# A change to a kernel

A Trainium2 kernel in raw Bass. Each change is traced through the code before it is run; then its result is given, and at the end why.

## The inputs

From the reference program:

~~~python
D_MODEL = 1024
BATCH = 1
SEQ = 512
DEPTH = 2
MEM_LEN = 256
HEAD_DIM = 64
N_SB_HEADS = 12
N_MEM_HEADS = 4
DIL_GROUPS = ((128, 1), (512, 4), (2048, 16))
HEADS_PER_GROUP = 4
N_DIL_HEADS = HEADS_PER_GROUP * len(DIL_GROUPS)
SB_WIDTH = N_SB_HEADS * HEAD_DIM
MEM_WIDTH = N_MEM_HEADS * HEAD_DIM
DIL_WIDTH = N_DIL_HEADS * HEAD_DIM
D_FF = 2816
CONV_WIDTH = 3
Q_BLOCK = 128
N_A_LAYERS = DEPTH // 2
N_B_LAYERS = DEPTH - N_A_LAYERS
EPS = 1e-6
ALIBI_MAX_BIAS = 8.0
kernel_name = "yoco_stickbreaking_dilated_hybrid"
_drawn_inputs = setup_inputs
def setup_inputs(seed: int = 0) -> dict:
    key = jax.random.key(seed)
    ks = jax.random.split(key, 24)
    def w(k, shape, fan_in):
        return jax.random.normal(k, shape, jnp.float32) * fan_in ** -0.5
    def gain(k, shape):
        return 1.0 + 0.02 * jax.random.normal(k, shape, jnp.float32)
    na, nb = N_A_LAYERS, N_B_LAYERS
    return {
        'x': jax.random.normal(ks[0], (BATCH, SEQ, D_MODEL), jnp.float32),
        'mem': jax.random.normal(ks[1], (BATCH, MEM_LEN, D_MODEL), jnp.float32),
        'a_norm_attn': gain(ks[2], (na, D_MODEL)),
        'a_w_in': w(ks[3], (na, D_MODEL, 3 * SB_WIDTH + MEM_WIDTH), D_MODEL),
        'a_w_out': w(ks[4], (na, SB_WIDTH + MEM_WIDTH, D_MODEL), SB_WIDTH + MEM_WIDTH),
        'a_norm_mem': gain(ks[5], (na, D_MODEL)),
        'a_w_mem_kv': w(ks[6], (na, D_MODEL, 2 * MEM_WIDTH), D_MODEL),
        'a_norm_ffn': gain(ks[7], (na, D_MODEL)),
        'a_ffn_up': w(ks[8], (na, D_MODEL, 2 * D_FF), D_MODEL),
        'a_ffn_conv': w(ks[9], (na, CONV_WIDTH, 2 * D_FF), CONV_WIDTH),
        'a_ffn_down': w(ks[10], (na, D_FF, D_MODEL), D_FF),
        'kv_norm': gain(ks[11], (D_MODEL,)),
        'w_kv_shared': w(ks[12], (D_MODEL, 2 * DIL_WIDTH), D_MODEL),
        'b_norm_attn': gain(ks[13], (nb, D_MODEL)),
        'b_w_in': w(ks[14], (nb, D_MODEL, DIL_WIDTH + MEM_WIDTH), D_MODEL),
        'b_w_out': w(ks[15], (nb, DIL_WIDTH + MEM_WIDTH, D_MODEL), DIL_WIDTH + MEM_WIDTH),
        'b_norm_mem': gain(ks[16], (nb, D_MODEL)),
        'b_w_mem_kv': w(ks[17], (nb, D_MODEL, 2 * MEM_WIDTH), D_MODEL),
        'b_norm_ffn': gain(ks[18], (nb, D_MODEL)),
        'b_ffn_up': w(ks[19], (nb, D_MODEL, 2 * D_FF), D_MODEL),
        'b_ffn_conv': w(ks[20], (nb, CONV_WIDTH, 2 * D_FF), CONV_WIDTH),
        'b_ffn_down': w(ks[21], (nb, D_FF, D_MODEL), D_FF),
        'final_norm': gain(ks[22], (D_MODEL,)),
    }
def setup_inputs(seed=0):
    import zlib
    import numpy as np
    out = dict(_drawn_inputs(seed))
    spreads = {}
    factors = {'a_norm_attn': 3.927,
     'a_norm_mem': 8.0,
     'a_norm_ffn': 3.849,
     'kv_norm': 8.0,
     'b_norm_attn': 8.0,
     'b_norm_mem': 8.0,
     'b_norm_ffn': 4.824,
     'final_norm': 2.828}
    for name, (base, spread) in spreads.items():
        noise = np.random.default_rng([zlib.crc32(name.encode()), seed]).standard_normal(out[name].shape)
        drawn = base * np.exp(spread * noise) if base else spread * noise
        out[name] = __import__('jax').numpy.asarray(drawn.astype(out[name].dtype))
    for name, factor in factors.items():
        out[name] = (out[name] * factor).astype(out[name].dtype)
    return out
~~~

## The kernel

This version passes the check below. Parts that the changes do not touch are left out, as marked.

~~~python
from contextlib import ExitStack
import numpy as np
import concourse.bass as bass
from concourse import mybir
F32 = mybir.dt.float32
F32R = mybir.dt.float32r
ALU = mybir.AluOpType
ACT = mybir.ActivationFunctionType
AX_X = mybir.AxisListType.X
P = 128
T = 512
D = 1024
KT = D // P
TT = T // P
M = 256
# ... lines 16 to 18 left out
FF = 2816
FT = FF // P
# ... lines 21 to 24 left out
RAW = 3
# ... lines 26 to 29 left out
N_QMA = 8
# ... lines 31 to 42 left out
C_ALL = 1664
C_R = 5 * P
CS_FROM = C_ID
G_A, G_MA, G_FA, G_KV, G_B, G_MB, G_FB = range(7)
# ... lines 47 to 65 left out
def build(nc, x, mem, a_norm_attn, a_w_in, a_w_out, a_norm_mem, a_w_mem_kv, a_norm_ffn, a_ffn_up, a_ffn_conv,
# ... lines 67 to 69 left out
    with ctx:
        def sb(name, shape, dt=F32):
            return ctx.enter_context(nc.sbuf_tensor(name, shape, dt))
        def sem(name):
            return ctx.enter_context(nc.semaphore(name))
        cs = sb("cs", [P, C_ALL - CS_FROM])
        cr = sb("cr", [P, C_R], F32R)
        hT = sb("hT", [P, KT, T])
        y_hi = sb("y_hi", [P, KT, T], F32R)
        y_lo = sb("y_lo", [P, KT, T], F32R)
# ... lines 80 to 85 left out
        gains = sb("gains", [P, 56])
        conv = sb("conv", [P, 6 * 44])
        rT = sb("rT", [P, T])
        ss = sb("ss", [P, T])
        sq = sb("sq", [P, 2, T])
        st = sb("st", [P, 208])
        banks = [ctx.enter_context(nc.psum_tensor(f"bank{i}", [P, T], F32)) for i in range(8)]
        mem_s = [banks[2], banks[3]]
        TR = banks[7]
        OB = banks[6]
        ZB = (banks[2], banks[3], banks[4], banks[5], banks[7])
        vv_gap = ar[:, 12288:15360].rearrange("p (n x d) -> p n x d", n=4 * TT, x=3)[:, :, 1, :]
        cst_nat = hT[:, 6:8, :].rearrange("p k t -> p (k t)")[:, 0:C_R]
        ident = cs[:, C_ID - CS_FROM:C_ID - CS_FROM + P]
        nones = cs[:, C_NONE - CS_FROM:C_NONE - CS_FROM + P]
        nst_r, ntri_r, mask_r, ident_r, nones_r = (cr[:, c:c + P] for c in (C_NST, C_NTRI, C_MASK, C_ID, C_NONE))
        def gain(norm, k):
            return gains[:, norm * 8 + k:norm * 8 + k + 1]
        oT_hi = ar[:, 0:4096].rearrange("p (k t) -> p k t", k=KT)
        oT_lo = ar[:, 4096:8192].rearrange("p (k t) -> p k t", k=KT)
        ym = ar[:, 0:8192].rearrange("p (l s k t) -> p l s k t", l=2, s=2, k=KT)
# ... lines 107 to 119 left out
        act_hi = ar[:, 0:11264].rearrange("p (k t) -> p k t", k=FT)
        act_lo = ar[:, 11264:22528].rearrange("p (k t) -> p k t", k=FT)
        wx_hi = ar[:, 0:4096].rearrange("p (i d) -> p i d", i=DX)
        wx_lo = ar[:, 4096:8192].rearrange("p (i d) -> p i d", i=DX)
        km = [t[:, 0:1024].rearrange("p (s f t) -> p s f t", s=2, f=2) for t in (am, bm)]
# ... lines 125 to 131 stand in the diff
        ze = af[:, 1024:2048].rearrange("p (b t) -> p b t", b=2)
        spf = af[:, 2048:3072].rearrange("p (b t) -> p b t", b=2)
        wf = af[:, 3072:4096].rearrange("p (b t) -> p b t", b=2)
        pm = af[:, 2048:3072]
        gv = ss[:, 3 * P:4 * P]
        cw_nat = rT
        cw2_nat = ss
        scB = af[:, 0:3840]
        biasB = af[:, 3840:4096]
        qkfs = [qkf, sq[:, 0, :]]
        vTs = [vT, sq[:, 1, :]]
        qms, pmTs = [qm, qmB], [pmT, pmTB]
        own0 = st[:, 24:40].rearrange("p (x h i) -> p x h i", x=2, h=2)
        nmax = st[:, 40:64].rearrange("p (g h r) -> p g h r", g=3, h=2)
        den = st[:, 64:88].rearrange("p (g h r) -> p g h r", g=3, h=2)
        coef = st[:, 88:112].rearrange("p (g h r) -> p g h r", g=3, h=2)
        nmin = st[:, 112:120].rearrange("p (h r) -> p h r", h=2)
        total = st[:, 120:128].rearrange("p (h r) -> p h r", h=2)
        coef0x = st[:, 128:160].rearrange("p (i h r) -> p i h r", i=4, h=2)
        coef0 = st[:, 160:168].rearrange("p (i h) -> p i h", i=4)
        smax = st[:, 168:172]
        ub = af[:, 0:1024].rearrange("p (b t) -> p b t", b=2)
        cb = af[:, 1024:2048].rearrange("p (b t) -> p b t", b=2)
        sg = af[:, 2048:2560]
        prod = af[:, 2560:3072]
        sqn = sq[:, 0, :]
# ... lines 158 to 164 stand in the diff
        evicted = sem("evicted")
        cr_ready, tab_tr, tab_ready = sem("cr_ready"), sem("tab_tr"), sem("tab_ready")
        m_sq, m_var, m_exp, m_norm, m_tr, ym_hi, ym_lo = (sem(n) for n in ("m_sq", "m_var", "m_exp", "m_norm", "m_tr", "ym_hi", "ym_lo"))
        x_tr, h_ready, yhi, ylo, sq_done, ss_add = (sem(n) for n in ("x_tr", "h_ready", "yhi", "ylo", "sq_done", "ss_add"))
        ss_done, r_guess, r_ready = sem("ss_done"), sem("r_guess"), sem("r_ready")
        act_self, dve_self = sem("act_self"), sem("dve_self")
        kq_f, kq_hi, kq_lo = sem("kq_f"), sem("kq_hi"), sem("kq_lo")
        km_hi = sem("km_hi")
        vt_ready, vt_tr, v_hi, v_lo = sem("vt_ready"), sem("vt_tr"), sem("v_hi"), sem("v_lo")
        vv_zero = sem("vv_zero")
        ms_done, mmx, mexp, mpn, mt_done, mpt_hi, mpt_lo, mav, mo_hi, mo_ev = (sem(n) for n in (
            "ms_done", "mmx", "mexp", "mpn", "mt_done", "mpt_hi", "mpt_lo", "mav", "mo_hi", "mo_ev"))
        z_done, ln_done, sp_max, sp_acc, sp_hi, sp_lo, cum_done, w_exp, wt_hi, wt_lo, av_done, o_hi, o_ev = (sem(n) for n in (
            "z_done", "ln_done", "sp_max", "sp_acc", "sp_hi", "sp_lo", "cum_done", "w_exp", "wt_hi", "wt_lo", "av_done",
            "o_hi", "o_ev"))
        f_done = sem("f_done")
        tap_done, conv_half, conv_done, silu_done, prod_done, act_hi_done, act_lo_done, down_done = (sem(n) for n in (
            "tap_done", "conv_half", "conv_done", "silu_done", "prod_done", "act_hi_done", "act_lo_done", "down_done"))
        sc_done, bmax, bexp, co_gather, co_diff, co_exp, co_spread, co_back, scaled, bt_done, pt_hi, pt_lo, bav = (
            sem(n) for n in ("sc_done", "bmax", "bexp", "co_gather", "co_diff", "co_exp", "co_spread", "co_back",
                             "scaled", "bt_done", "pt_hi", "pt_lo", "bav"))
        o_mm, o_sum = sem("o_mm"), sem("o_sum")
        oa_mm, oa_sum = sem("oa_mm"), sem("oa_sum")
        ld_gf, h_tr, h_moved = sem("ld_gf"), sem("h_tr"), sem("h_moved")
        fin_mm, fin_x, fin_var, fin_sq, fin_guess, fin_out, stored = (sem(n) for n in (
# ... lines 190 to 266 left out
        def nb(jj, s):
            return N_ATB + B_TILES.index((jj, s))
# ... lines 269 to 279 left out
            return [(n - N_ATA) // 3 for n in finished(before) if (n - N_ATA) % 3 == 2]
        def pair_v_bank(j):
            return banks[(N_ATA + 3 * j + 2) % 2][:].rearrange("p (k f) -> p k f", k=TT)
        def mem_value(n):
            return 2 * (n // 4) + n % 4 - 2
# ... lines 285 to 291 stand in the diff
        fin_s = st[:, 0:8]
        fin_v0 = st[:, 8:12]
        fin_v = st[:, 12:16]
        fin_l = st[:, 16:20]
        fin_r = st[:, 20:24]
        fin_t = st[:, 24:28]
        fin_u = st[:, 28:32]
        def half(hf):
            return slice(T * hf, T * (hf + 1))
        def y_wait(e, k):
            return Y0[e] + (Y_B.index(("y", k)) if e == 2 else k) + 1
        def ykv_wait(k):
            return Y0[2] + Y_B.index(("kv", k)) + 1
# ... lines 305 to 320 left out
        def tile_source(n):
            if n < N_QMA:
                return cols((a_w_mem_kv, b_w_mem_kv)[n // 4][0], P * (n % 4))
            if n < N_ATA:
                return cols(a_w_in[0], 3 * SBW + P * (n - N_QMA))
# ... lines 326 to 335 left out
                j = B_ORDER[j]
                return (cols(w_kv_shared, P * j), cols(b_w_in[0], P * j), cols(w_kv_shared, SBW + P * j))[s]
            u, e = divmod(n - N_OUTB, KT // 2)
            return b_w_out[0].rearrange("(k u p) f -> u p k f", u=2, p=P)[u][:, :, 2 * P * e:2 * P * (e + 1)]
# ... lines 340 to 354 stand in the diff
                dst = raw[:, m % RAW, :]
                if len(src.shape) == 3:
                    dst = dst.rearrange("p (k f) -> p k f", k=src.shape[1])
                sp.dma_start(dst, src).then_inc(raw_full[m % RAW], 16)
            def ffn_loads(n_up, n_dn, w_up, w_dn):
# ... lines 360 to 363 left out
                with sp.Fori(0, 7) as i:
# ... lines 365 to 369 left out
                if n_dn == N_DNA:
                    with sp.Fori(0, 3) as i:
                        for j in range(6):
                            load(i * 6 + (n_dn + 4 + j), n_dn + 4 + j, w_dn[bass.ds(i * 6 * P + P * (4 + j), P), :])
                else:
                    sp.wait_ge(act_lo_done, FT + 1)
                    sp.dma_start(g_fin, final_norm.partition_broadcast(P)).then_inc(ld_gf, 16)
                    for j in range(4, FT):
                        load(n_dn + j, n_dn + j, w_dn[P * j:P * (j + 1), :])
                        if 6 <= j:
                            sp.wait_ge(h_tr, KT)
                            h_move(j - 6)
            def h_move(n):
                b, c = divmod(n, 4)
                sp.dma_start(h_nat[32 * c:32 * (c + 1), :, :].rearrange("p t (k b q) -> p (t k) b q", k=KT, b=4)[:, :, b, :],
# ... lines 385 to 391 stand in the diff
                load(n, n, tile_source(n))
            ffn_loads(N_UPB, N_DNB, b_ffn_up[0], b_ffn_down[0])
            for t in range(TT):
                for hf in range(2):
                    sp.wait_ge(fin_out, 2 * t + hf + 1)
                    sp.dma_start(out[0, P * t:P * (t + 1), half(hf)], x_nat[:, t, half(hf)]).then_inc(stored, 16)
            sp.wait_ge(stored, 16 * 2 * TT)
        @block.gpsimd
        def _(pool):
            def squares(e):
                for k in range(KT):
                    c = 8 * e + k
                    pool.wait_ge(sq_done, c + 1)
                    if c:
                        pool.wait_ge(ss_add, c)
# ... lines 407 to 412 left out
                    else:
                        ins = nc.gpsimd.tensor_tensor(ss[:], ss[:], sq[:, k % 2, :], ALU.add)
                    ins.then_inc(ss_add, 1)
# ... lines 416 to 418 left out
            for t in range(U + 4):
                if t >= 4:
# ... lines 421 to 425 left out
                    nc.gpsimd.tensor_scalar(ww[:, u % 2, 0, 0:n], wf[:, u % 2, 0:n], 1.0, 0.0,
                                            ALU.mult, ALU.add).then_inc(wt_hi, 1)
                if 1 <= t <= U:
# ... lines 429 to 446 left out
                    nc.gpsimd.tensor_scalar(spb[:, 0, o:o + n], f, 1.0, 0.0, ALU.mult, ALU.add).then_inc(sp_hi, 1)
# ... lines 448 to 451 left out
        def _(act):
            def link(ins):
                selfcount["act"] += 1
                ins.then_inc(act_self, 1)
                act.wait_ge(act_self, selfcount["act"])
            def ring(n, m=None, turn=0):
                m = n if m is None else m
                act.wait_ge(raw_full[m % RAW], turn * 32 + 16 * (m // RAW + 1))
                if m >= SPLIT:
                    act.wait_ge(tile_done, n - (SPLIT - 1))
                nc.scalar.activation(w_hi[:, m % SPLIT, :], raw[:, m % RAW, :], ACT.Copy).then_inc(hi_done, 1)
            def absorb(e, k):
                c = 8 * e + k
                act.wait_ge(h_ready, c + 1)
                g = (G_A, G_FA, G_B, G_FB)[e]
                nc.scalar.activation(y_hi[:, k, :], hT[:, k, :], ACT.Copy, scale=gain(g, k)).then_inc(yhi, 1)
# ... lines 468 to 473 stand in the diff
                nc.scalar.activation(rT[:], newt, ACT.Exp, scale=-0.5).then_inc(r_guess, 1)
            def v_high(iv, dst, src):
                act.wait_ge(vt_tr, iv + 1)
                nc.scalar.activation(dst, src, ACT.Copy).then_inc(v_hi, 1)
# ... lines 478 to 503 stand in the diff
            for n in range(8):
                l, f = divmod(n, 4)
                ring(n + 2)
                if f < 2:
# ... lines 508 to 514 stand in the diff
                    act.wait_ge(mt_done, i)
                for qt in range(TT):
                    nc.scalar.activation(pm[:, M * qt:M * (qt + 1)], banks[2 + qt // 2][:, M * (qt % 2):M * (qt % 2) + M],
                                         ACT.Exp, bias=st[:, 8 + qt:9 + qt],
                                         accum_out=st[:, 12 + qt:13 + qt]).then_inc(mexp, 1)
            def mem_pt_high(i):
# ... lines 521 to 523 left out
                for kt in range(2):
                    nc.scalar.activation(pmTs[i // MH][:, 0, kt, :], banks[4 + kt][:], ACT.Copy).then_inc(mpt_hi, 1)
            def mem_o_high(i):
# ... lines 527 to 529 left out
                nc.scalar.activation(oT_hi[r:r + DH, 6 + m // 2, :], OB[0:DH, :], ACT.Copy).then_inc(mo_hi, 1)
# ... lines 531 to 541 left out
            def fill_events(fill):
                for n in finished(fill):
                    j, s = divmod(n - N_ATA, 3)
                    ring(n + 2)
                    if s < 2:
# ... lines 547 to 554 stand in the diff
            qk_high(1, qm[:, 0, 1, :])
            for g in range(6):
                mem_slot(0, g)
                for j in v_due(MEM_FILL, g):
                    pair_v_high(j)
                fill_events(MEM_FILL[g])
            def out_event_a(q, k):
                u, x = divmod(q, KT)
                if k == OUT_KS_A[u][-1]:
                    if x % 2:
                        ring(N_OUTA + q // 2 + 2)
                    if u:
                        absorb(1, x)
            for t in range(U + 5):
# ... lines 569 to 590 left out
                if t >= 5 and (t - 5) % UP == UP - 1:
                    j = (t - 5) // UP
                    act.wait_ge(av_done, t - 4)
                    nc.scalar.activation(oT_hi[:, j, :], OB[:], ACT.Copy).then_inc(o_hi, 1)
            for q, k in OUT_REST:
                out_event_a(q, k)
            def ffn(l, n_up, n_dn):
                def tile(c, n, m, turn, f):
                    if not (isinstance(n, int) and n == n_up):
                        ring(n + 2, m + 2, turn)
                    act.wait_ge(evicted, n + 1 - 22 * l)
                    nc.scalar.activation(cb[:, m % 2, :], ub[:, m % 2, :], ACT.Copy, scale=f).then_inc(tap_done, 1)
                def pair(q, n, m, turn, fa, fg):
# ... lines 604 to 610 left out
                    nc.scalar.activation(act_hi[:, q - FT * l, :] if isinstance(q, int) else
                                         act_hi[:, bass.ds(q - FT * l, 1), :], prod, ACT.Copy).then_inc(act_hi_done, 1)
# ... lines 613 to 633 left out
                if l == 0:
# ... lines 635 to 638 left out
                    for what, k in Y_B:
                        if what == "y":
                            absorb(2, k)
                        else:
                            nc.scalar.activation(ykv_hi[:, k, :], hT[:, k, :], ACT.Copy,
                                                 scale=gain(G_KV, k)).then_inc(yhi, 1)
# ... lines 645 to 667 left out
            def scores(jj):
                g = jj % 3
                for hp in range(2):
                    act.wait_ge(bmax, 2 * jj + hp + 1)
                    for i, (o, w) in enumerate(score_blocks(g, hp)):
                        a, b = (own0[:, 0, hp], own0[:, 1, hp]) if g == 0 else (nmax[:, g, hp], den[:, g, hp])
                        nc.scalar.activation(scB[:, o:o + w], scB[:, o:o + w], ACT.Exp, bias=a[:, i:i + 1],
                                             accum_out=b[:, i:i + 1]).then_inc(bexp, 1)
            def ratios(jp):
                act.wait_ge(co_diff, jp + 1)
                nc.scalar.activation(st[:, 88:112], st[:, 88:112], ACT.Exp).then_inc(co_exp, 1)
            def batch_high(jp, b):
# ... lines 680 to 684 left out
                nc.scalar.activation(pT[pt_buffer(jp, b)][0][:, 0:n], banks[2 + b % 4][:, 0:n], ACT.Copy).then_inc(pt_hi, 1)
            def output_high(jp, b):
                if BATCHES[b][3]:
                    hi, lo, src, hd = out_views(jp, b)
                    act.wait_ge(bav, 8 * jp + b + 1)
                    nc.scalar.activation(hi, src, ACT.Copy).then_inc(o_hi, 1)
# ... lines 691 to 702 left out
            for t in range(TT):
                for hf in range(2):
                    act.wait_ge(fin_x, 2 * t + hf + 1)
                    nc.scalar.activation(sq[:, hf, :], x_nat[:, t, half(hf)], ACT.Square,
                                         accum_out=fin_s[:, 2 * t + hf:2 * t + hf + 1]).then_inc(fin_sq, 1)
# ... lines 708 to 711 left out
                nc.scalar.activation(fin_r[:, t:t + 1], fin_l[:, t:t + 1], ACT.Exp, scale=-0.5).then_inc(fin_guess, 1)
        @block.vector
        def _(dve):
            def link(ins):
                selfcount["dve"] += 1
                ins.then_inc(dve_self, 1)
                dve.wait_ge(dve_self, selfcount["dve"])
            def ring(n, m=None):
                m = n if m is None else m
                dve.wait_ge(hi_done, n + 1)
                nc.vector.tensor_tensor(w_lo[:, m % SPLIT, :], raw[:, m % RAW, :], w_hi[:, m % SPLIT, :].bitcast(F32),
                                        ALU.subtract).then_inc(lo_done, 1)
            def absorb_low(e, k):
                g = (G_A, G_FA, G_B, G_FB)[e]
                dve.wait_ge(yhi, y_wait(e, k))
                nc.vector.scalar_tensor_tensor(out=y_lo[:, k, :], in0=hT[:, k, :], scalar=gain(g, k),
                                               in1=y_hi[:, k, :].bitcast(F32), op0=ALU.mult,
                                               op1=ALU.subtract).then_inc(ylo, 1)
            def rms(e):
# ... lines 731 to 733 left out
                link(nc.vector.tensor_tensor(sqn, sqn, newt, ALU.mult))
                link(nc.vector.tensor_scalar(sqn, sqn, -0.5, 1.5, ALU.mult, ALU.add))
                ins = nc.vector.tensor_tensor(rT[:], rT[:], sqn, ALU.mult)
                ins.then_inc(r_ready, 1)
                dve.wait_ge(r_ready, e + 1)
            def v_low(iv, dst, hi, src):
                dve.wait_ge(v_hi, iv + 1)
                nc.vector.tensor_tensor(dst, src, hi.bitcast(F32), ALU.subtract).then_inc(v_lo, 1)
            nc.vector.memset(st[:, 200:201], EPS).then_inc(dve_self, 1)
            selfcount["dve"] += 1
            dve.wait_ge(m_sq, 2)
            link(nc.vector.tensor_scalar(st[:, 4:6], st[:, 0:2], 1.0 / D, EPS, ALU.mult, ALU.add))
            nc.vector.memset(st[:, 201:202], 0.0).then_inc(m_var, 1)
            dve.wait_ge(m_exp, 1)
            link(nc.vector.tensor_tensor(st[:, 0:2], st[:, 6:8], st[:, 6:8], ALU.mult))
            link(nc.vector.tensor_tensor(st[:, 0:2], st[:, 0:2], st[:, 4:6], ALU.mult))
            link(nc.vector.tensor_scalar(st[:, 0:2], st[:, 0:2], -0.5, 1.5, ALU.mult, ALU.add))
            link(nc.vector.tensor_tensor(st[:, 6:8], st[:, 6:8], st[:, 0:2], ALU.mult))
            for t in range(2):
# ... lines 753 to 775 stand in the diff
                if f >= 2:
                    dve.wait_ge(tile_done, n + 1)
                    if f == 3 or l == 1:
                        dve.wait_ge(vt_tr, 2 * l + f - 2)
                    nc.vector.tensor_copy(m_vT, banks[n % 2][:, 0:M]).then_inc(evicted, 1)
                else:
                    dve.wait_ge(km_hi, 2 * l + f + 1)
                    nc.vector.tensor_tensor(km[l][:, 1, f, :], banks[n % 2][:, 0:M], km[l][:, 0, f, :].bitcast(F32),
                                            ALU.subtract).then_inc(evicted, 1)
            for n in range(8):
                if n:
                    x_tile(n)
                ring(n + 2)
                mem_tile(n)
# ... lines 790 to 798 stand in the diff
                    dve.wait_ge(kq_lo, i)
                nc.vector.scalar_tensor_tensor(out=by_tile(qkfs[l]), in0=tokens(banks[n % 2][:], residues), scalar=scale,
                                               in1=tokens(rT[:], residues), op0=ALU.mult,
                                               op1=ALU.mult).then_inc(evicted, 1)
                dve.wait_ge(evicted, ev_count(n))
                nc.vector.engine_nop().then_inc(kq_f, 1)
            def qk_low(i, dst, hi, l=0):
                dve.wait_ge(kq_hi, i + 1)
                nc.vector.tensor_tensor(dst, qkfs[l], hi.bitcast(F32), ALU.subtract).then_inc(kq_lo, 1)
            def v_float(iv, n, l=0, residues=False):
                dve.wait_ge(tile_done, n + 1)
                dve.wait_ge(vt_tr, iv)
                nc.vector.tensor_tensor(by_tile(vTs[l]), tokens(banks[n % 2][:], residues), tokens(rT[:], residues),
                                        ALU.mult).then_inc(evicted, 1)
            def mem_slot(l, g):
                if g >= 2:
# ... lines 815 to 818 left out
                    nc.vector.tensor_tensor(oT_lo[r:r + DH, 6 + m // 2, :], OB[0:DH, :],
                                            oT_hi[r:r + DH, 6 + m // 2, :].bitcast(F32), ALU.subtract).then_inc(mo_ev, 1)
                if 1 <= g <= MH:
                    i = MH * l + g - 1
                    for kt in range(2):
                        dve.wait_ge(mpt_hi, 2 * i + kt + 1)
                        nc.vector.tensor_tensor(pmTs[l][:, 1, kt, :], banks[4 + kt][:], pmTs[l][:, 0, kt, :].bitcast(F32),
                                                ALU.subtract).then_inc(mpt_lo, 1)
                if g < MH:
# ... lines 828 to 834 left out
                    link(nc.vector.reciprocal(st[:, 16:20], st[:, 12:16]))
                    for qt in range(TT):
                        ins = nc.vector.tensor_scalar(pm[:, M * qt:M * (qt + 1)], pm[:, M * qt:M * (qt + 1)],
                                                      st[:, 16 + qt:17 + qt], None, ALU.mult)
                    ins.then_inc(mpn, 1)
            def pair_v_low(j):
                v_low(4 + j, vv_heads(j, 1), vv_heads(j, 0), by_head(pair_v_bank(j)))
                dve.wait_ge(v_lo, 4 + j + 1)
                nc.vector.engine_nop().then_inc(evicted, 1)
            def fill_events(fill):
                for n in finished(fill):
                    j, s = divmod(n - N_ATA, 3)
                    if s < 2:
                        qk_float(2 + 2 * j + s, n, (QSCALE, 1.0)[s])
                    else:
                        dve.wait_ge(tile_done, n + 1)
                        dve.wait_ge(vt_tr, 4 + j)
                        nc.vector.tensor_tensor(vTs[0], banks[n % 2][:], rT[:], ALU.mult).then_inc(vt_ready, 1)
# ... lines 853 to 860 stand in the diff
            qk_float(1, N_QMA + 1, QSCALE)
            ring(N_QMA + 3)
            qk_low(1, qm[:, 1, 1, :], qm[:, 0, 1, :])
            for g in range(6):
# ... lines 865 to 868 left out
            def out_event_a(q, k):
# ... lines 870 to 879 left out
                nc.vector.tensor_tensor(hT[:, x, :], hT[:, x, :], banks[x % 2][:], ALU.add).then_inc(oa_sum, 1)
                dve.wait_ge(oa_sum, q + 1)
                if u:
                    nc.vector.engine_nop().then_inc(h_ready, 1)
                if x % 2:
                    nc.vector.engine_nop().then_inc(evicted, 1)
# ... lines 886 to 891 left out
            for t in range(U + 5):
                if 2 <= t < U + 2:
# ... lines 894 to 897 left out
                    nc.vector.tensor_tensor(spb[:, 1, o:o + n], sp_f32(u), spb[:, 0, o:o + n].bitcast(F32),
                                            ALU.subtract).then_inc(sp_lo, 1)
                if 4 <= t < U + 4:
# ... lines 901 to 903 left out
                    nc.vector.tensor_tensor(ww[:, u % 2, 1, 0:n], wf[:, u % 2, 0:n], ww[:, u % 2, 0, 0:n].bitcast(F32),
                                            ALU.subtract).then_inc(wt_lo, 1)
# ... lines 906 to 918 left out
                if t >= 5 and (t - 5) % UP == UP - 1:
                    j = (t - 5) // UP
                    dve.wait_ge(o_hi, j + 1)
                    nc.vector.tensor_tensor(oT_lo[:, j, :], OB[:], oT_hi[:, j, :].bitcast(F32),
                                            ALU.subtract).then_inc(o_ev, 1)
            def ffn(l, n_up, n_dn):
                def tile(c, n, m, taps):
                    dve.wait_ge(tile_done, n + 1)
                    if m >= N_UPA + 2:
                        dve.wait_ge(tap_done, c - 1)
                    u, o = ub[:, m % 2, :], cb[:, m % 2, :]
                    nc.vector.tensor_tensor(u, banks[m % 2][:], rT[:], ALU.mult).then_inc(evicted, 1)
                    if not (isinstance(n, int) and n == n_up):
                        ring(n + 2, m + 2)
                    dve.wait_ge(tap_done, c + 1)
                    nc.vector.scalar_tensor_tensor(out=o[:, 1:T], in0=u[:, 0:T - 1], scalar=taps[1], in1=o[:, 1:T],
                                                   op0=ALU.mult, op1=ALU.add).then_inc(conv_half, 1)
                    dve.wait_ge(conv_half, c + 1)
                    nc.vector.scalar_tensor_tensor(out=o[:, 2:T], in0=u[:, 0:T - 2], scalar=taps[0], in1=o[:, 2:T],
                                                   op0=ALU.mult, op1=ALU.add).then_inc(conv_done, 1)
# ... lines 939 to 1017 left out
            def scores(jj):
                jp, g = divmod(jj, 3)
                for hp in range(2):
# ... lines 1021 to 1033 left out
                    dst = own0[:, 0, hp, :] if g == 0 else nmax[:, g, hp, :]
                    nc.vector.tensor_scalar(dst, smax, -1.0, None, ALU.mult).then_inc(bmax, 1)
                    dve.wait_ge(bmax, 2 * jj + hp + 1)
            def coefficients(jp):
# ... lines 1038 to 1043 left out
                for g in range(3):
                    ins = nc.vector.tensor_tensor(coef[:, g], nmin, nmax[:, g], ALU.subtract)
# ... lines 1046 to 1073 left out
            def output_low(jp, b):
                if BATCHES[b][3]:
                    hi, lo, src, hd = out_views(jp, b)
                    dve.wait_ge(o_hi, PAIRS + hd + 1)
                    nc.vector.tensor_tensor(lo, src, hi.bitcast(F32), ALU.subtract).then_inc(o_ev, 1)
            def out_event(q, k):
# ... lines 1080 to 1089 left out
                nc.vector.tensor_tensor(hT[:, x, :], hT[:, x, :], banks[x % 2][:], ALU.add).then_inc(o_sum, 1)
                dve.wait_ge(o_sum, q + 1)
                if u:
                    nc.vector.engine_nop().then_inc(h_ready, 1)
                if x % 2:
                    nc.vector.engine_nop().then_inc(evicted, 1)
# ... lines 1096 to 1108 left out
            def fin_scale(t):
# ... lines 1110 to 1113 left out
                for hf in range(2):
                    nc.vector.tensor_scalar(x_nat[:, t, half(hf)], h_nat[:, t, half(hf)], u, r, ALU.mult,
                                            ALU.mult).then_inc(fin_out, 1)
            for t in range(TT):
                for hf in range(2):
                    dve.wait_ge(fin_mm, 2 * t + hf + 1)
# ... lines 1120 to 1123 left out
                    dve.wait_ge(fin_x, 2 * t + hf + 1)
# ... lines 1125 to 1135 left out
        def _(pe):
            mm = nc.tensor.matmul
            def steps(n, m, ks, y, y_ready=None, width=T):
                bank = banks[m % 2][:, 0:width]
                for k in ks:
                    if y_ready is not None:
                        y_ready(k)
                    w = [t[:, m % SPLIT, P * k:P * (k + 1)] for t in (w_hi, w_lo)]
                    mm(bank, w[0], y[0][:, k, :], start=(k == 0), stop=False)
                    mm(bank, w[0], y[1][:, k, :], start=False, stop=False)
                    last = mm(bank, w[1], y[0][:, k, :], start=False, stop=(k == KT - 1))
                if KT - 1 in ks:
                    last.then_inc(tile_done, 1)
            def tile(n, m, l, y, y_ready=None, width=T):
                pe.wait_ge(lo_done, n + 1)
                if m >= 2:
                    pe.wait_ge(evicted, n - 1 - 22 * l)
                steps(n, m, range(KT), y, y_ready, width)
            def sum_squares(e):
                pe.wait_ge(ss_add, 8 * (e + 1))
                if e:
# ... lines 1157 to 1185 stand in the diff
            def vt_ready_of(iv):
                if 4 <= iv < 10:
                    return vt_ready, iv - 3
                n = (2, 3, 6, 7)[iv] if iv < 4 else nb(iv - 10, 2)
# ... lines 1190 to 1198 stand in the diff
            for n in range(8):
                if n:
# ... lines 1201 to 1207 stand in the diff
                    v_transpose(mem_value(n - 1), 2)
# ... lines 1209 to 1216 stand in the diff
                m = i % MH
                r, f = DH * (m % 2), m // 2
                pe.wait_ge(kq_lo, last_q)
                if i:
                    pe.wait_ge(mexp, 4 * i)
                for qt in range(TT):
                    o = banks[2 + qt // 2][:, M * (qt % 2):M * (qt % 2) + M]
                    for s, (a, b) in enumerate(((0, 0), (0, 1), (1, 0))):
# ... lines 1225 to 1227 left out
            def mem_transposes(i):
# ... lines 1229 to 1231 left out
                for kt in range(2):
                    for qt in range(TT):
                        last = nc.tensor.transpose(banks[4 + kt][:, P * qt:P * (qt + 1)],
                                                   pm[:, M * qt + P * kt:M * qt + P * (kt + 1)], ident)
# ... lines 1236 to 1253 left out
            def fill(span):
# ... lines 1255 to 1257 left out
                while s < span[1]:
                    n, k = N_ATA + s // 8, s % 8
                    e = min(span[1], s - k + 8)
                    if k == 0:
                        pe.wait_ge(lo_done, n + 1)
                        pe.wait_ge(evicted, n - 1)
                    steps(n, n, range(k, k + e - s), y)
                    s = e
            def out_step_a(q, k):
# ... lines 1267 to 1270 left out
                if k == ks[0]:
                    pe.wait_ge(lo_done, n + 1)
                    if q < 2:
                        pe.wait_ge(evicted, ev_count(N_OUTA - 2 + q))
# ... lines 1275 to 1355 left out
            def later_sums(u):
                hp, blocks, n = unit(u)[1:]
                dst = ZB[u % 5]
# ... lines 1359 to 1543 left out
~~~

## The check

Each version is built for the chip and then run in the instruction-level simulator with its race detector on. The run must end, and the outputs must be finite and agree with the reference within bounds. A version can fail by a data race, a semaphore race, a deadlock, NaN or inf, wrong values, a read of memory that it has not written, or a refusal by the build. The simulator fills memory that was never written with NaN and refuses most reads of bytes that still belong to an earlier tile.

## Change 1, to the kernel above

~~~diff
--- before.py
+++ after.py
@@ -125,7 +125,10 @@
         vm = [t[:, 1024:2048].rearrange("p (s k f) -> p s k f", s=2, k=2) for t in (am, bm)]
         x_nat = af[:, 0:4096].rearrange("p (t d) -> p t d", t=TT)
         m_nat = hT[:, 0:4, :].rearrange("p k t -> p (k t)").rearrange("p (t d) -> p t d", t=2)
-        m_junk = hT[:, 4:8, :].rearrange("p k t -> p (k t)").rearrange("p (t d) -> p t d", t=2)
+        m_junk = [sq[:].rearrange("p b t -> p (b t)"), hT[:, 4:6, :].rearrange("p k t -> p (k t)")]
+        TAB = banks[5]
+        MT = [(banks[2], banks[3], OB, TR)[k // 2][:, M * (k % 2):M * (k % 2) + M] for k in range(KT)]
+        YM_B = [6, 7, 4, 5, 2, 3, 0, 1]
         qkf = af[:, 0:512]
         vT = af[:, 512:1024]
         m_vT = rT[:, 0:M]
@@ -158,7 +161,9 @@
         ykv_hi = ar[:, 11264:15360].rearrange("p (k t) -> p k t", k=KT)
         ykv_lo = ar[:, 15360:19456].rearrange("p (k t) -> p k t", k=KT)
         newt = sq[:, 1, :]
-        ld_cst, ld_mem, ld_x, ld_g, ld_cw = (sem(n) for n in ("ld_cst", "ld_mem", "ld_x", "ld_g", "ld_cw"))
+        ld_id, ld_cst, ld_g, ld_cw = (sem(n) for n in ("ld_id", "ld_cst", "ld_g", "ld_cw"))
+        ld_mem = [sem(f"ld_mem_rows{t}") for t in range(2)]
+        ld_x = [sem(f"ld_x_cols{hf}") for hf in range(2)]
         raw_full = [sem(f"raw_full{i}") for i in range(RAW)]
         hi_done, lo_done = sem("hi_done"), sem("lo_done")
         tile_done = sem("tile_done")
@@ -285,7 +290,6 @@
         Y0 = [0, 8, 16, 32]
         Y_B = [("y", 0)] + [t for k in range(4) for t in (("y", k + 1), ("kv", k))] + \
             [("y", k) for k in range(5, KT)] + [("kv", k) for k in range(4, KT)]
-        YM_BANK = (banks[2], banks[3], OB)
         h_blk = af[:, 0:4096].rearrange("p (c t k q) -> p c t k q", c=4, t=TT, k=KT)
         h_nat = hT[:].rearrange("p k t -> p (k t)").rearrange("p (t d) -> p t d", t=TT)
         g_fin = cs[:, C_D0 - CS_FROM:C_D0 - CS_FROM + D]
@@ -340,15 +344,9 @@
         block = ctx.enter_context(nc.Block())
         @block.sync
         def _(sp):
-            sp.dma_start(cs[:], cst[:, CS_FROM:C_ALL]).then_inc(ld_cst, 16)
-            sp.dma_start(cst_nat, cst[:, 0:C_R]).then_inc(ld_cst, 16)
-            sp.dma_start(m_nat, mem[0].rearrange("(t p) d -> p t d", p=P)).then_inc(ld_mem, 16)
-            for i, g in enumerate((a_norm_attn[0], a_norm_mem[0], a_norm_ffn[0], kv_norm, b_norm_attn[0],
-                                   b_norm_mem[0], b_norm_ffn[0])):
-                sp.dma_start(gv[8 * i:8 * i + 8, :], g.rearrange("(k p) -> k p", p=P)).then_inc(ld_g, 16)
-            for dst, src in ((cw_nat, a_ffn_conv[0]), (cw2_nat, b_ffn_conv[0])):
-                sp.dma_start(dst[0:2 * FT, 0:3 * P].rearrange("f (t p) -> f t p", t=3),
-                             src.rearrange("t (f p) -> f t p", p=P)).then_inc(ld_cw, 16)
+            sp.dma_start(cs[:, 0:2 * P], cst[:, CS_FROM:CS_FROM + 2 * P]).then_inc(ld_id, 16)
+            for t in range(2):
+                sp.dma_start(m_nat[:, t, :], mem[0, P * t:P * (t + 1), :]).then_inc(ld_mem[t], 16)
             def load(n, m, src):
                 if m >= RAW:
                     sp.wait_ge(lo_done, n - (RAW - 1))
@@ -385,7 +383,12 @@
                              h_blk[32 * b:32 * (b + 1), c, :, :, :].rearrange("p t k q -> p (t k) q")).then_inc(h_moved, 16)
             for n in range(N_UPA):
                 if n == 2:
-                    sp.dma_start(x_nat, x[0].rearrange("(t p) d -> p t d", p=P)).then_inc(ld_x, 16)
+                    for hf in range(2):
+                        sp.dma_start(x_nat[:, :, half(hf)],
+                                     x[0, :, half(hf)].rearrange("(t p) d -> p t d", p=P)).then_inc(ld_x[hf], 16)
+                if n == 3:
+                    sp.dma_start(cst_nat, cst[:, 0:C_R]).then_inc(ld_cst, 16)
+                    sp.dma_start(cs[:, 2 * P:C_ALL - CS_FROM], cst[:, CS_FROM + 2 * P:C_ALL]).then_inc(ld_cst, 16)
                 load(n, n, tile_source(n))
             ffn_loads(N_UPA, N_DNA, a_ffn_up[0], a_ffn_down[0])
             for n in range(N_QMB, N_UPB):
@@ -468,6 +471,12 @@
                 if c >= 2:
                     act.wait_ge(ss_add, c - 1)
                 nc.scalar.activation(sq[:, k % 2, :], hT[:, k, :], ACT.Square).then_inc(sq_done, 1)
+            def absorb_x(k):
+                act.wait_ge(x_tr, k + 1)
+                nc.scalar.activation(y_hi[:, k, :], banks[4 + k % 2][:], ACT.Copy, scale=gain(G_A, k)).then_inc(yhi, 1)
+                if k >= 2:
+                    act.wait_ge(ss_add, k - 1)
+                nc.scalar.activation(sq[:, k % 2, :], banks[4 + k % 2][:], ACT.Square).then_inc(sq_done, 1)
             def rms(e):
                 act.wait_ge(ss_done, e + 1)
                 link(nc.scalar.activation(newt, TR[:], ACT.Ln, scale=-1.0 / D, bias=st[:, 200:201]))
@@ -478,26 +487,32 @@
             def qk_high(i, dst, l=0):
                 act.wait_ge(kq_f, i + 1)
                 nc.scalar.activation(dst, qkfs[l], ACT.Copy).then_inc(kq_hi, 1)
+            for i, g in enumerate((a_norm_attn[0], a_norm_mem[0], a_norm_ffn[0], kv_norm, b_norm_attn[0],
+                                   b_norm_mem[0], b_norm_ffn[0])):
+                act.dma_start(gv[8 * i:8 * i + 8, :], g.rearrange("(k p) -> k p", p=P)).then_inc(ld_g, 16)
+            for dst, src in ((cw_nat, a_ffn_conv[0]), (cw2_nat, b_ffn_conv[0])):
+                act.dma_start(dst[0:2 * FT, 0:3 * P].rearrange("f (t p) -> f t p", t=3),
+                              src.rearrange("t (f p) -> f t p", p=P)).then_inc(ld_cw, 16)
             nc.scalar.preload_act_table_set("natural_log_exp_and_others")
-            act.wait_ge(ld_cst, 32)
-            nc.scalar.activation(cr[:], cst_nat, ACT.Copy).then_inc(cr_ready, 1)
-            act.wait_ge(ld_mem, 16)
-            act.wait_ge(cr_ready, 1)
             for t in range(2):
-                nc.scalar.activation(m_junk[:, t, :], m_nat[:, t, :], ACT.Square, accum_out=st[:, t:t + 1]).then_inc(m_sq, 1)
+                act.wait_ge(ld_mem[t], 16)
+                nc.scalar.activation(m_junk[t], m_nat[:, t, :], ACT.Square, accum_out=st[:, t:t + 1]).then_inc(m_sq, 1)
             act.wait_ge(m_var, 1)
             link(nc.scalar.activation(st[:, 2:4], st[:, 4:6], ACT.Ln))
             nc.scalar.activation(st[:, 6:8], st[:, 2:4], ACT.Exp, scale=-0.5).then_inc(m_exp, 1)
             act.wait_ge(tab_tr, 1)
-            link(nc.scalar.activation(gains[:], TR[:, 0:56], ACT.Copy))
-            nc.scalar.activation(conv[:], TR[:, 64:64 + 264], ACT.Copy).then_inc(tab_ready, 1)
+            link(nc.scalar.activation(gains[:], TAB[:, 0:56], ACT.Copy))
+            nc.scalar.activation(conv[:], TAB[:, 64:64 + 264], ACT.Copy).then_inc(tab_ready, 1)
+            def mem_high(l, k):
+                act.wait_ge(m_tr, k // 2 + 1)
+                nc.scalar.activation(ym[:, l, 0, k, :], MT[k], ACT.Copy, scale=gain((G_MA, G_MB)[l], k)).then_inc(ym_hi, 1)
             ring(0)
-            ring(1)
             for k in range(KT):
-                act.wait_ge(m_tr, k + 1)
-                for l, g in ((0, G_MA), (1, G_MB)):
-                    nc.scalar.activation(ym[:, l, 0, k, :], YM_BANK[k % 3][:, 0:M], ACT.Copy,
-                                         scale=gain(g, k)).then_inc(ym_hi, 1)
+                mem_high(0, k)
+                if k == 3:
+                    ring(1)
+            for k in YM_B[0:4]:
+                mem_high(1, k)
             def mem_v_high(iv):
                 l, f = divmod(iv, 2)
                 v_high(iv, vm[l][:, 0, :, P * f:P * (f + 1)], TR[:, 0:M].rearrange("p (k f) -> p k f", k=2))
@@ -508,7 +523,13 @@
                     nc.scalar.activation(km[l][:, 0, f, :], banks[n % 2][:, 0:M], ACT.Copy).then_inc(km_hi, 1)
                 if n in (3, 4, 7):
                     mem_v_high(mem_value(n - 1))
-                absorb(0, n)
+                absorb_x(n)
+                if n < 2:
+                    mem_high(1, YM_B[2 * n + 4])
+                    mem_high(1, YM_B[2 * n + 5])
+                if n == 3:
+                    act.wait_ge(ld_cst, 32)
+                    nc.scalar.activation(cr[:], cst_nat, ACT.Copy).then_inc(cr_ready, 1)
             def mem_exp(i):
                 act.wait_ge(mmx, i + 1)
                 if i:
@@ -547,8 +568,8 @@
                         if j >= 2:
                             act.wait_ge(z_done, UP * (j - 1))
                         qk_high(2 + 2 * j + s, qk[:, j % 2, s, 0, :])
+            mem_v_high(3)
             ring(N_QMA + 2)
-            mem_v_high(3)
             rms(0)
             qk_high(0, qm[:, 0, 0, :])
             ring(N_QMA + 3)
@@ -753,23 +774,26 @@
                 nc.vector.tensor_scalar(m_nat[:, t, :], m_nat[:, t, :], st[:, 6 + t:7 + t], None,
                                         ALU.mult).then_inc(m_norm, 1)
             dve.wait_ge(tab_ready, 1)
+            def mem_low(l, k):
+                dve.wait_ge(ym_hi, KT * l + (YM_B.index(k) if l else k) + 1)
+                nc.vector.scalar_tensor_tensor(out=ym[:, l, 1, k, :], in0=MT[k], scalar=gain((G_MA, G_MB)[l], k),
+                                               in1=ym[:, l, 0, k, :].bitcast(F32), op0=ALU.mult,
+                                               op1=ALU.subtract).then_inc(ym_lo, 1)
             ring(0)
             for k in range(KT):
-                for l, g in ((0, G_MA), (1, G_MB)):
-                    dve.wait_ge(ym_hi, 2 * k + l + 1)
-                    if l == 0:
-                        dve.wait_ge(ym_hi, 2 * k + 2)
-                    nc.vector.scalar_tensor_tensor(out=ym[:, l, 1, k, :], in0=YM_BANK[k % 3][:, 0:M],
-                                                   scalar=gain(g, k), in1=ym[:, l, 0, k, :].bitcast(F32),
-                                                   op0=ALU.mult, op1=ALU.subtract).then_inc(ym_lo, 1)
-                if k == 1:
+                mem_low(0, k)
+                if k == 5:
                     ring(1)
+            for k in YM_B[0:4]:
+                mem_low(1, k)
             def mem_v_low(iv):
                 l, f = divmod(iv, 2)
                 v_low(iv, vm[l][:, 1, :, P * f:P * (f + 1)], vm[l][:, 0, :, P * f:P * (f + 1)],
                       TR[:, 0:M].rearrange("p (k f) -> p k f", k=2))
             def x_tile(n):
                 dve.wait_ge(x_tr, n + 1)
+                if n == 6:
+                    dve.wait_ge(cr_ready, 1)
                 nc.vector.tensor_copy(hT[:, n, :], banks[4 + n % 2][:]).then_inc(h_ready, 1)
             def mem_tile(n):
                 l, f = divmod(n, 4)
@@ -790,9 +814,15 @@
                 if n in (3, 4, 7):
                     mem_v_low(mem_value(n - 1))
                 if n == 0:
-                    dve.wait_ge(m_tr, KT)
+                    dve.wait_ge(m_tr, KT // 2)
                     x_tile(0)
-                absorb_low(0, n)
+                dve.wait_ge(yhi, n + 1)
+                nc.vector.scalar_tensor_tensor(out=y_lo[:, n, :], in0=banks[4 + n % 2][:], scalar=gain(G_A, n),
+                                               in1=y_hi[:, n, :].bitcast(F32), op0=ALU.mult,
+                                               op1=ALU.subtract).then_inc(ylo, 1)
+                if n < 2:
+                    mem_low(1, YM_B[2 * n + 4])
+                    mem_low(1, YM_B[2 * n + 5])
             def qk_float(i, n, scale, l=0, residues=False):
                 dve.wait_ge(tile_done, n + 1)
                 if i:
@@ -853,8 +883,8 @@
                     ring(n + 2)
                     if s < 2:
                         qk_low(2 + 2 * j + s, qk[:, j % 2, s, 1, :], qk[:, j % 2, s, 0, :])
+            mem_v_low(3)
             ring(N_QMA + 2)
-            mem_v_low(3)
             rms(0)
             qk_float(0, N_QMA, QSCALE)
             qk_low(0, qm[:, 1, 0, :], qm[:, 0, 0, :])
@@ -1157,29 +1187,30 @@
                     pe.wait_ge(r_ready, e)
                 pe.wait_ge(v_lo, (4, 10, 10, 16)[e])
                 mm(TR[:], nones, ss[:], start=True, stop=True).then_inc(ss_done, 1)
-            pe.wait_ge(ld_cst, 32)
+            pe.wait_ge(ld_id, 16)
             pe.wait_ge(ld_g, 16 * 7)
             pe.wait_ge(ld_cw, 32)
-            nc.tensor.transpose(TR[:, 0:56], gv[0:56, :], ident[0:56, 0:56])
+            nc.tensor.transpose(TAB[:, 0:56], gv[0:56, :], ident[0:56, 0:56])
             for l, nat in enumerate((cw_nat, cw2_nat)):
                 for t in range(3):
                     o = 64 + (3 * l + t) * 2 * FT
-                    last = nc.tensor.transpose(TR[:, o:o + 2 * FT], nat[0:2 * FT, P * t:P * (t + 1)],
+                    last = nc.tensor.transpose(TAB[:, o:o + 2 * FT], nat[0:2 * FT, P * t:P * (t + 1)],
                                                ident[0:2 * FT, 0:2 * FT])
             last.then_inc(tab_tr, 1)
             pe.wait_ge(m_norm, 2)
             for k in range(KT):
-                if k >= 3:
-                    pe.wait_ge(ym_lo, 2 * (k - 2))
                 for t in range(2):
-                    last = nc.tensor.transpose(YM_BANK[k % 3][:, P * t:P * (t + 1)], m_nat[:, t, P * k:P * (k + 1)], ident)
-                last.then_inc(m_tr, 1)
+                    last = nc.tensor.transpose(MT[k][:, P * t:P * (t + 1)], m_nat[:, t, P * k:P * (k + 1)], ident)
+                if k % 2:
+                    last.then_inc(m_tr, 1)
             def v_transpose(iv, count):
                 pe.wait_ge(vt_ready_of(iv)[0], vt_ready_of(iv)[1])
                 src = m_vT if count == 2 else vTs[iv >= 10]
                 dst = banks[(N_ATA + 3 * (iv - 4) + 2) % 2] if 4 <= iv < 10 else TR
                 if iv and dst is TR:
                     pe.wait_ge(v_lo, iv)
+                if iv == 0:
+                    pe.wait_ge(ym_lo, KT + 2)
                 for t in range(count):
                     last = nc.tensor.transpose(dst[:, P * t:P * (t + 1)], src[:, P * t:P * (t + 1)], ident)
                 last.then_inc(vt_tr, 1)
@@ -1190,9 +1221,10 @@
                 return evicted, ev_count(n)
             pe.wait_ge(tab_ready, 1)
             def x_transposes(n):
-                pe.wait_ge(ld_x, 16)
+                pe.wait_ge(ld_x[n // 4], 16)
                 if n >= 2:
-                    pe.wait_ge(h_ready, n - 1)
+                    pe.wait_ge(ylo, n - 1)
+                    pe.wait_ge(sq_done, n - 1)
                 for t in range(TT):
                     last = nc.tensor.transpose(banks[4 + n % 2][:, P * t:P * (t + 1)], x_nat[:, t, P * n:P * (n + 1)], ident)
                 last.then_inc(x_tr, 1)
@@ -1201,7 +1233,9 @@
                     x_transposes(n)
                 def ready(k):
                     if n == 0:
-                        pe.wait_ge(ym_lo, 2 * k + 2)
+                        pe.wait_ge(ym_lo, k + 1)
+                    if n == 4 and k == 0:
+                        pe.wait_ge(ym_lo, 2 * KT)
                 l = n // 4
                 tile(n, n, 0, (ym[:, l, 0], ym[:, l, 1]), ready, M)
                 if n in (3, 4, 7):
@@ -1209,8 +1243,11 @@
                 if n == 0:
                     x_transposes(0)
             y = (y_hi, y_lo)
-            tile(N_QMA, N_QMA, 0, y, lambda k: pe.wait_ge(ylo, y_wait(0, k)))
+            pe.wait_ge(lo_done, N_QMA + 1)
+            pe.wait_ge(evicted, N_QMA - 1)
+            steps(N_QMA, N_QMA, range(0, 3), y, lambda k: pe.wait_ge(ylo, y_wait(0, k)))
             v_transpose(3, 2)
+            steps(N_QMA, N_QMA, range(3, KT), y, lambda k: pe.wait_ge(ylo, y_wait(0, k)))
             sum_squares(0)
             tile(N_QMA + 1, N_QMA + 1, 0, y)
             def mem_scores(i, km, last_q):
~~~

### Trace

1. The hunks, in order.
- `m_junk` becomes `sq` and `hT[:, 4:6]`. New names: `TAB = banks[5]`, `MT[k]` (half k%2 of banks 2, 3, OB=6, TR=7), `YM_B`.
- Semaphores: `ld_id` is new; `ld_mem` and `ld_x` become two each. `YM_BANK` goes.
- SP: loads `cs[:, 0:256]` and mem in two row blocks; x in two column halves at n==2; `cst_nat` and the rest of `cs` at n==3.
- ACT: `absorb_x` reads `banks[4 + k % 2]` directly; gain and conv DMAs move here; `cr` copy moves to n==3; `mem_high`; `mem_v_high(3)` precedes `ring(N_QMA + 2)`.
- DVE: `mem_low`; `cr_ready` wait at `x_tile(6)`; `m_tr` wait 4; inline `y_lo` from PSUM; `mem_v_low(3)` moved.
- PE: `ld_id` wait; tables into TAB; mem transposes into MT, `m_tr` counts to 4; `ym_lo` waits; `x_transposes` waits on `ylo`, `sq_done`; tile N_QMA split round `v_transpose(3, 2)`.

2. Constants. `CS_FROM = C_ID`, so `ident` is `cs[:, 0:128]`, covered by `ld_id` 16. The value of `C_NONE` is left out; `nones` is first read in `sum_squares(0)`. `cst_nat = hT[:, 6:8]` is read by the `cr` copy after `ld_cst` 32 and overwritten by `x_tile(6)` after `cr_ready` 1; `x_tile(7)` follows on DVE. `m_junk[1]` is `hT[:, 4:6]`, disjoint from `m_nat` (0:4) and `cst_nat`; DVE's `m_sq` 2 wait precedes its writes there.

3. TAB, bank 5. PE writes it after `ld_g` 112 and `ld_cw` 32; ACT reads after `tab_tr` 1. The next PE write to bank 5 is `x_transposes(1)`, behind `pe.wait_ge(tab_ready, 1)`. `m_vT` in `rT` is written by DVE after its own `tab_ready` wait, which implies the transposes of `cw_nat` are done.

4. MT, TensorE against readers. `m_tr` rises after k=1, 3, 5, 7, that is once per finished bank. `mem_high(l, k)` waits `m_tr >= k//2+1`: k=0,1 need 1 (bank 2), k=6,7 need 4 (bank 7). PE writes the next pair into another bank meanwhile. `x_tile(0)` overwrites `m_nat` only after `m_tr` 4, all sixteen transposes.

5. MT, ScalarE against VectorE. ACT order and `ym_hi` values: l=0 k=0..7 give 1..8; l=1 k=6,7,4,5 give 9..12; n=0 gives k=2,3 (13,14); n=1 gives k=0,1 (15,16). `mem_low` waits `8*l + index + 1`, which matches these counts. Do the two engines touch one bank together? `mem_low(0, 0)` waits `ym_hi >= 1` and reads `MT[0]`, bank 2 columns 0:256. ACT's next instruction, `mem_high(0, 1)`, waits only `m_tr >= 1`, already met, and reads `MT[1]`, bank 2 columns 256:512, all 128 partitions. ACT waits on no `ym_lo`. DVE first runs `ring(0)`, whose `hi_done` 1 comes from ACT's `ring(0)`, earlier than `mem_high(0, 0)`, so it orders nothing here. The Trainium skill, "PSUM — Partial Sum Buffer", states that any two different engines on one bank and quadrant collide, ScalarE read with VectorE read included, even at disjoint columns. The removed DVE line `dve.wait_ge(ym_hi, 2 * k + 2)` for l == 0 kept DVE off a bank until ACT's second read of it had finished; it has no successor. The same unordered pair recurs for k=2/3 (bank 3), 4/5 (bank 6), 6/7 (bank 7). Also `mem_low(0, 7)` (wait 8) reads bank 7 while ACT's `mem_high(1, 6)` reads bank 7 next. This is a bank conflict in the first phase.

6. `absorb_x(k)` and banks 4/5. The old `absorb` read `hT` after `h_ready`. Now ACT waits `x_tr >= k+1` and reads `banks[4 + k % 2]` twice (Copy, Square). DVE's `x_tile(n)` waits the same `x_tr >= n+1` and copies the same bank. For n=0: ACT reads bank 4 after `x_tr` 1, DVE reads bank 4 after `m_tr` 4 and `x_tr` 1, with no semaphore between them. The inline `y_lo` op waits `yhi >= n+1`, which orders it after the Copy, but ACT's Square on the same bank is issued right after the Copy and DVE does not wait on `sq_done`. A second unordered ScalarE/VectorE pair, on each of the eight trips.

7. Bank reuse by PE. `x_transposes(n)`, n>=2, waits `ylo >= n-1` and `sq_done >= n-1`: for n=2, `ylo` 1 is DVE's last read of bank 4 for n=0 (the copy precedes it on the queue) and `sq_done` 1 is ACT's last. For n=7 the values are 6, the readers of tile 5. `ld_x[n // 4]`: columns 128n lie in half n//4, correct. `v_transpose(0)` writes TR after `ym_lo >= 10`; DVE's tenth is `mem_low(1, 7)`, the last read of bank 7, and it implies `ym_hi` 10. Tile n=4 reads `ym[:, 1]` after `ym_lo` 16, which also frees banks 2, 3 and 6 before their later writes.

8. `sq` as junk. `m_junk[0]` is written by ACT before `m_sq`; the Square of `absorb_x(0)` writes `sq[:, 0]` later on ACT, after the `m_var` wait that DVE raises once `m_sq` is 2. For k>=2 the `ss_add >= k-1` wait protects the Pool's read. `ss` holds `gv` and `cw2_nat`; Pool writes it after `sq_done`, which follows ACT's `tab_tr` wait.

9. Progress. PE tile 0 needs `lo_done` 1 and `ym_lo` k+1; DVE's `ring(1)` at k=5 needs `hi_done` 2, given by ACT at k=3. n=0: ACT `ring(2)`, km copy, `absorb_x(0)` after PE's `x_transposes(0)`; DVE follows. Tile 4's `ym_lo` 16 arrives at DVE n=1, dependent on ACT n=1 and `x_tr` 2, issued before tile 1. `ld_cst` DMAs issue before `load(3)`, with no wait ahead of them. End: `v_transpose(3, 2)` needs the eviction of tile 7 and `v_lo` 3, both from DVE n=7; `steps` k=0..2 need `ylo` 3 only. `mem_v_high(3)` then needs `vt_tr` 4, and `lo_done >= 9` came from DVE's `ring(8)` at n=6. `start` is set at k=0 only; the interleaved transposes go to bank 7, not bank 0. No cycle appears.

10. Operands. The DVE ops take one PSUM input plus an SBUF pointer scalar; the ACT DMAs are plain copies with +16. `h_ready` still reaches 8 through `x_tile`. Each `ld_*` wait asks for the full count.

11. Weighing. Counts, data flow and progress close. Two places remain unordered: ScalarE and VectorE reading one PSUM bank, first `mem_low(0, 0)` against `mem_high(0, 1)` on bank 2, then `x_tile`/`y_lo` against `absorb_x` on banks 4 and 5. The missing order follows from the printed lines on every schedule, and the first is met during the memory phase. Both accesses are reads, so the forecast depends on the check treating such a pair as a bank conflict, as the skill page does for the chip. The expected first failure is a PSUM bank conflict.

Verdict before the run: it fails with a data race (chance of passing: 30 in 100).

### Result

The version failed with a data race.

~~~text
PsumBankConflict: PSUM bank conflict (core 0): DVE READ(bank2) and the earlier Activation READ(bank2) both use PSUM bank 2, partitions 0-31, and nothing orders them: the earlier instruction is Activation instruction #18 and engine DVE is only synchronized with Activation instructions through #17.
Prior Instruction I-876 : ACT Activation wait:S[m_tr]>=1 out=[dt.float32r@ar_set+256:[[22528, 128], [1, 256]]] in=[dt.float32@bank2_set+256:[[512, 128], [1, 256]], 0, dt.float32@gains_set+9:[[56, 128], [1, 1]], 0] func=ActivationFunctionType.Copy  update:S[ym_hi]++1
Current Instruction I-2519 : DVE TensorScalarPtr wait:S[ym_hi]>=1 out=[dt.float32r@ar_set+2048:[[22528, 128], [1, 256]]] in=[dt.float32@bank2_set:[[512, 128], [1, 256]], dt.float32@gains_set+8:[[56, 128], [1, 1]], dt.float32@ar_set:[[22528, 128], [1, 256]]] op0=AluOpType.mult reverse0=False op1=AluOpType.subtract reverse1=False apply_transpose=False is_tensor_scalar_addr=False is_scalar_tensor_tensor=True is_tensor_tensor_scan=False negate_second_output=False  update:S[ym_lo]++1
~~~

## Trying a fix

Step 5 already found this: Activation #18 is `mem_high(0, 1)`, the DVE instruction waiting `ym_hi` >= 1 is `mem_low(0, 0)`, both on bank 2. Repair must order both directions per bank, and cover step 6's pairs on banks 4 and 5 through `sq_done`.

~~~diff
--- before.py
+++ after.py
@@ -506,4 +506,6 @@
             def mem_high(l, k):
                 act.wait_ge(m_tr, k // 2 + 1)
+                if l:
+                    act.wait_ge(ym_lo, 2 * (k // 2) + 2)
                 nc.scalar.activation(ym[:, l, 0, k, :], MT[k], ACT.Copy, scale=gain((G_MA, G_MB)[l], k)).then_inc(ym_hi, 1)
             ring(0)
@@ -776,5 +778,5 @@
             dve.wait_ge(tab_ready, 1)
             def mem_low(l, k):
-                dve.wait_ge(ym_hi, KT * l + (YM_B.index(k) if l else k) + 1)
+                dve.wait_ge(ym_hi, KT * l + 2 * ((YM_B.index(k) if l else k) // 2) + 2)
                 nc.vector.scalar_tensor_tensor(out=ym[:, l, 1, k, :], in0=MT[k], scalar=gain((G_MA, G_MB)[l], k),
                                                in1=ym[:, l, 0, k, :].bitcast(F32), op0=ALU.mult,
@@ -793,4 +795,5 @@
             def x_tile(n):
                 dve.wait_ge(x_tr, n + 1)
+                dve.wait_ge(sq_done, n + 1)
                 if n == 6:
                     dve.wait_ge(cr_ready, 1)
~~~

DVE now enters each MT bank after both ScalarE reads, and ScalarE returns for l=1 only after both DVE reads; its largest count, `ym_lo` 8, needs only `ym_hi` 8 and `hi_done` 2, both issued earlier. `sq_done` n+1 puts both DVE reads behind both ScalarE reads, and `absorb_x(n)` seems to need only earlier DVE trips. The remaining risk is a wait in left-out Pool lines or another hidden bank conflict. Chance of passing: 82 in 100.

The patched version passed the check.

The pass confirms that the three edits together leave no unordered pair that the check finds; the patched version was not run on a chip. It is real ordering, a cure. The `ym_lo` and `sq_done` waits were never tested alone. Given up: `x_tile(n)` for `n` >= 1 heads its trip, so DVE's `ring(n + 2)` also waits for ScalarE's Square. That `absorb_x(n)` needs only earlier DVE trips rests partly on left-out lines, those of Pool that raise `ss_add`; the run ended, so no deadlock arose there.

## Why change 1 failed

The rule that decides the case comes from the Trainium skill, "PSUM — Partial Sum Buffer": two different engines on one bank and quadrant at once collide, reads and disjoint columns included. On a chip an overlap raises `PSUM_COLLISION` and readers mostly get wrong data (not run).

Before the change, `dve.wait_ge(ym_hi, 2 * k + 2)` held DVE back until both ScalarE reads of a bank were done, and `absorb` read `hT`, not banks 4 and 5.

The trace in hindsight. The forecast was right, and step 5 decided it. Step 9's "with no wait ahead of them" holds: loads 0 to 2 skip the `lo_done` wait, since `m >= RAW` is false for them. The result settles step 11's doubt: the check counts a read against a read as a bank conflict. Step 6's pair was not reached in the failing run, and the patched version orders it too. Steps 2, 8 and 9 rested partly on left-out lines: `C_NONE`, Pool's first write of `ss`, and the value of `SPLIT`, which sets the `tile_done` wait in `ring` ahead of the `km` copy.

To carry over. When a change packs two tiles into one PSUM bank, or points a second engine at a bank, check the waits in both directions for each bank and 32-partition quadrant that both engines touch: the consumer's wait on tile k does not order it against the other engine's next read of that bank. Reads at disjoint columns count.
